# A change to a kernel

A Trainium2 kernel in Tile. Each change is traced through the code before it is run; then its result is given, and at the end why.

## The inputs

From the reference program:

~~~python
D_MODEL = 1024
BATCH = 1
SEQ = 1024
DEPTH = 1
MLA_HEADS = 8
QK_NOPE = 64
QK_ROPE = 32
V_HEAD = 64
Q_LORA = 256
KV_LORA = 128
ROPE_THETA = 10000.0
Q_BLOCK = 128
MLA_WIDTH = MLA_HEADS * V_HEAD
RWKV_HEADS = 8
RWKV_HEAD = 64
RWKV_WIDTH = RWKV_HEADS * RWKV_HEAD
DECAY_LORA = 64
A_LORA = 64
GATE_LORA = 128
GN_EPS = 64e-5
N_BRANCHES = 2
MIX_WIDTH = MLA_WIDTH + RWKV_WIDTH
FFN_HIDDEN = 2816
CONV_WIDTH = 3
NORM_EPS = 1e-6
MLA_COLS = Q_LORA + KV_LORA + QK_ROPE
RWKV_COLS = 3 * RWKV_WIDTH + A_LORA + 2 * DECAY_LORA + 2 * GATE_LORA
GATE_COLS = N_BRANCHES * D_MODEL
IN_COLS = MLA_COLS + RWKV_COLS + GATE_COLS
kernel_name = "hybrid_mla_rwkv7_gated_encoder"
~~~

The reference program's inputs, by name, type and shape:

~~~text
x: float32 [1, 1024, 1024]
positions: int32 [1, 1024]
norm_mix_g: float32 [1, 1024]
w_in: float32 [1, 1024, 4448]
b_gate: float32 [1, 2, 1024]
q_a_norm_g: float32 [1, 256]
kv_a_norm_g: float32 [1, 128]
w_uq: float32 [1, 256, 768]
w_ukv: float32 [1, 128, 1024]
qn_norm_g: float32 [1, 64]
qr_norm_g: float32 [1, 32]
kn_norm_g: float32 [1, 64]
kr_norm_g: float32 [1, 32]
shift_mu: float32 [1, 2, 1984]
w0: float32 [1, 2, 512]
w2: float32 [1, 2, 64, 512]
a0: float32 [1, 512]
a2: float32 [1, 64, 512]
g2: float32 [1, 2, 128, 512]
k_k: float32 [1, 512]
k_a: float32 [1, 512]
r_k: float32 [1, 8, 64]
ln_x_g: float32 [1, 512]
ln_x_b: float32 [1, 512]
w_o: float32 [1, 1024, 1024]
w_merge: float32 [1, 1024, 1024]
norm_ffn_g: float32 [1, 1024]
w_ffn_gate: float32 [1, 1024, 2816]
w_ffn_up: float32 [1, 1024, 2816]
ffn_conv_w: float32 [1, 3, 2816]
ffn_conv_b: float32 [1, 2816]
w_ffn_down: float32 [1, 2816, 1024]
~~~

## The kernel

This version passes the check below. Parts that the changes do not touch are left out, as marked.

~~~python
import math
from contextlib import ExitStack
import numpy as np
import concourse.bass as bass
import concourse.tile as tile
from concourse import mybir
from concourse._compat import with_exitstack
F32 = mybir.dt.float32
R = mybir.dt.float32r
I32 = mybir.dt.int32
AF = mybir.ActivationFunctionType
ALU = mybir.AluOpType
AX_X = mybir.AxisListType.X
PSUM = bass.MemoryType.PSUM
DRAM = bass.MemoryType.DRAM
D = 1024
T = 1024
FFN = 2816
NF = FFN // 128
NCH = 16
C = 64
NPAIR = 4
DECAY = math.exp(-0.5)
GN_EPS = 64e-5
EPS = 1e-6
GROUPS = ((0, 6), (6, 12), (12, 17), (17, 22))
C_ID, C_B64, C_ONE, C_CTR, C_B16, C_MF, C_TI = 0, 128, 256, 384, 512, 640, 768
C_FREQ = 1280
C_EPS = 1281
C_GNE = 1282
C_KKB = 1283
NCONST = 1284
KK_SHIFT = 22
SC_BUFS = 2
NG_A = 8
XORDER = (("w", 0), ("x", 0), ("x", 1), ("w", 1), ("x", 2), ("x", 3), ("m", 0, 0), ("m", 0, 1), ("m", 1, 0), ("m", 1, 1),
          ("m", 0, 2), ("m", 1, 2), ("m", 0, 3), ("m", 1, 3), ("x", 4), ("x", 5), ("x", 6), ("x", 7), ("w", 2),
          *(("m", t, k) for k in range(4, 8) for t in range(2)), *(("m", 2, k) for k in range(8)))
PE_BUFS = 2
PH_BUFS = 5
PL_BUFS = 4
LAG = 4
PROLOGUE = {
    0: ((0, 0, "a0", 9), (0, 0, "a1", 9)), 6: ((0, 0, None, 2),), 7: ((0, 0, None, 2),), 8: ((0, 0, "inv", 9), (0, 1, "b0", 9)),
    10: ((0, 1, "b1", 9),), **{k: ((0, 1, None, 1),) for k in range(14, 20)}, 20: ((0, 1, "sb", 9),), 26: ((0, 0, "u", 9),),
    **{k: ((0, 1, None, 1),) for k in range(28, 32)}, 33: ((1, 0, "a0", 9),),
    38: ((0, 0, "y", 9),), 41: ((0, 0, "t", 9), (1, 0, "a1", 9),),
    **{k: ((1, 0, None, 1),) for k in range(48, 52)}, 52: ((1, 0, "inv", 9),), 60: ((1, 1, "b0", 9),),
}
SLOT = {
    0: ((1, 1, "b1", 9),), **{k: ((1, 1, None, 1),) for k in range(3, 9)}, 9: ((1, 1, "sb", 9),),
    **{k: ((1, 1, None, 1),) for k in range(11, 15)},
    13: ((1, 1, None, 1), (2, 0, "a0", 9), (1, 0, "u", 9)),
    14: ((1, 1, None, 1), (2, 0, "a1", 9),), 15: ((1, 0, "y", 9),), 17: ((1, 0, "t", 9),),
    18: ((2, 0, None, 2),), 19: ((2, 0, None, 2),), 22: ((2, 0, "inv", 9), (2, 1, "b0", 9),),
}
GN_AT = 8
QUOTA = (0.09, 0.205, 0.32, 0.435, 0.55, 0.665, 0.78, 1.0)
CT_BUFS = 2
VSPEC = (
    ("gmix", 8), ("bgate", 16), ("mp", 16), ("mn", 16), ("gqa", 2), ("gkva", 1), ("gqn", 1), ("gkn", 1),
    ("gq1", 1), ("gq2", 1), ("gkr", 1), ("w0f", 4), ("w0b", 4), ("a0", 4), ("kk", 4), ("ka", 4), ("rk", 4),
    ("lng", 4), ("lnb", 4), ("gffn", 8), ("cw0", NF), ("cw1", NF), ("cw2", NF), ("cb", NF),
)
VOFF = {}
_o = 0
for _n, _w in VSPEC:
    VOFF[_n] = _o
    _o += _w
NVEC = _o
T_CQ, T_CKV, T_L1, T_L2, T_GF, T_GB, T_RKV, T_GATE = 0, 2, 3, 4, 5, 6, 7, 19
NT_IN = 35
@with_exitstack
def block_kernel(ctx: ExitStack, tc: tile.TileContext, a):
    nc = tc.nc
    V, S, G = nc.vector, nc.scalar, nc.gpsimd
    mult, add, sub = ALU.mult, ALU.add, ALU.subtract
    H = (slice(0, 64), slice(64, 128))
    NOSYNC = mybir.DependencyInfo(mybir.DependencyClass.NoSync, mybir.DependencyReason.DATA)
    def pool(name, bufs=1, side="left", space=bass.MemoryType.SB):
        return tc.tile_pool(name=name, bufs=bufs, side=side, space=space, reuse_waits="tile")
    def psum(name, bufs=1, side="left"):
        return tc.tile_pool(name=name, bufs=bufs, side=side, space=PSUM, reuse_waits="tile")
    cp = ctx.enter_context(pool("cp"))
    dr = ctx.enter_context(tc.tile_pool(name="dr", bufs=1, space=DRAM))
    SETS = {AF.Exp: "natural_log_exp_and_others", AF.Ln: "natural_log_exp_and_others", AF.Sigmoid: "sigmoid_and_others",
            AF.Tanh: "sigmoid_and_others", AF.Sin: "trig_and_small", AF.Silu: "silu_and_others"}
    cur = {"set": None, "load": None, "group": []}
    def act(out, in_, func, **kw):
        name = SETS.get(func)
        if name is None:
            return S.activation(out, in_, func, **kw)
        if name != cur["set"]:
            ld = S.preload_act_table_set(name)
            for g in cur["group"]:
                tc.add_manual_dep(ld.ins, g.ins.name, NOSYNC, reason="table set order")
            if cur["load"] is not None and not cur["group"]:
                tc.add_manual_dep(ld.ins, cur["load"].ins.name, NOSYNC, reason="table set order")
            cur.update(set=name, load=ld, group=[])
        i = S.activation(out, in_, func, **kw)
        tc.add_manual_dep(i.ins, cur["load"].ins.name, NOSYNC, reason="table set order")
        cur["group"].append(i)
        return i
    cst = cp.tile([128, NCONST], F32, name="cst")
    nc.sync.dma_start(cst, a["consts"])
    vec = cp.tile([128, NVEC], F32, name="vec")
# ... lines 107 to 115 left out
    def vc(name, i=0, rows=slice(0, 128)):
        o = VOFF[name] + i
        return vec[rows, o:o + 1]
    def dt(name, shape):
        return dr.tile(shape, F32, name=name)
    d_gate = [dt(f"d_gate{j}", [128, T]) for j in range(16)]
    d_gl = [dt(f"d_gl{d}", [128, T]) for d in range(2)]
    d_rw = {q: [dt(f"d_{q}{p}", [128, T]) for p in range(NPAIR)]
            for q in ("r", "v", "kk", "x1", "x2", "s0", "s1", "bo")}
    d_qh = [dt(f"d_qh{h}", [96, T]) for h in range(8)]
# ... lines 126 to 131 left out
    d_vl = dt("d_vl", [4, 128, 8, 128])
    d_oa = [dt(f"d_oa{p}", [128, T]) for p in range(NPAIR)]
    d_ob = [dt(f"d_ob{p}", [128, T]) for p in range(NPAIR)]
    def halves(n=T):
        return [slice(i, i + 512) for i in range(0, n, 512)]
    def split(x, hi, lo, eng=None):
        S.copy(hi, x)
        (eng or G).tensor_tensor(out=lo, in0=x, in1=hi.bitcast(F32), op=sub)
    wpool = {}
    def wload(src, n, tag="w"):
        wp = wpool[tag]
        raw = wp.tile([128, n], F32, tag=f"{tag}raw", name=f"{tag}raw")
        nc.sync.dma_start(raw, src)
        hi = wp.tile([128, n], R, tag=f"{tag}hi", name=f"{tag}hi")
        lo = wp.tile([128, n], R, tag=f"{tag}lo", name=f"{tag}lo")
        split(raw, hi, lo)
        return hi, lo
    def mm3(ps, wh, wl, xs, first=True, last=True):
        n = len(xs)
        for k, (xh, xl) in enumerate(xs):
            ws = slice(k * 128, (k + 1) * 128)
            for hs in halves():
                nc.tensor.matmul(ps[:, hs], wh[:, ws], xh[:, hs], start=(first and k == 0), stop=False)
                nc.tensor.matmul(ps[:, hs], wh[:, ws], xl[:, hs], start=False, stop=False)
            for hs in halves():
                nc.tensor.matmul(ps[:, hs], wl[:, ws], xh[:, hs], start=False, stop=(last and k == n - 1))
    def mm32(ps, w, x, first=True, last=True):
        for hs in halves():
            nc.tensor.matmul(ps[:, hs], w, x[:, hs], start=first, stop=last)
    def rsqrt_(out, ss, scale, bias):
        act(out, ss, AF.Ln, scale=scale, bias=bias)
        act(out, out, AF.Exp, scale=-0.5)
    scb_ = ExitStack()
    cbp = scb_.enter_context(pool("cbp"))
    smask = cbp.tile([128, 512], F32, name="smask")
    G.memset(smask, 1.0)
    G.memset(smask.rearrange("p (c t) -> p c t", t=C)[:, :, 0:1], 0.0)
    TTt = [cbp.tile([128, NCH, C], F32, name=f"TT{d}") for d in range(2)]
# ... lines 170 to 176 left out
    rstd = hp.tile([128, T], F32, name="rstd")
    hx = [(hp.tile([128, T], R, name=f"hh{k}"), hp.tile([128, T], R, name=f"hl{k}")) for k in range(8)]
    wpool["w"] = saR.enter_context(pool("wpa", 2, side="right"))
    saL = ExitStack()
    psm = saL.enter_context(psum("psm", 2))
    ap_ = saL.enter_context(pool("ap"))
    cosT, sinT = (ap_.tile([128, T], F32, name=n) for n in ("cosT", "sinT"))
    cqh, cql = (ap_.tile([128, 2, T], R, name=n) for n in ("cqh", "cql"))
    ckh, ckl = (ap_.tile([128, T], R, name=n) for n in ("ckh", "ckl"))
    l1, l2 = (ap_.tile([128, T], F32, name=n) for n in ("l1", "l2"))
    a2w = ap_.tile([128, 512], F32, name="a2w")
    HT = (slice(0, 512), slice(512, 1024))
    def big():
        ps = psA.tile([128, T], F32, tag="b2", name="b2")
        return ps
    def up1():
        return psm.tile([128, 512], F32, tag="up", name="up")
    def ss1():
        return psm.tile([128, 512], F32, tag="ss", name="ss")
    def mmk(outs, wh, wl, x, first, last):
        xh, xl = x
        for o, hs in zip(outs, HT):
            nc.tensor.matmul(o, wh, xh[:, hs], start=first, stop=False)
            nc.tensor.matmul(o, wh, xl[:, hs], start=False, stop=False)
        for o, hs in zip(outs, HT):
            nc.tensor.matmul(o, wl, xh[:, hs], start=False, stop=last)
    cqps = [big(), big()]
    ckps = [up1(), up1()]
    first3 = [[cqps[0][:, hs] for hs in HT], [cqps[1][:, hs] for hs in HT], ckps]
    with pool("xp") as xp:
        xt = [xp.tile([128, T], F32, name=f"xt{k}") for k in range(8)]
        acc = xp.tile([128, T], F32, name="xacc")
        w3 = {}
        def wl3(t):
            w3[t] = wload(a["w_in"][t], 1024)
        def ld(k):
            nc.sync.dma_start(xt[k], a["xT"][k * 128:(k + 1) * 128, :])
            hh, hl = hx[k]
            S.activation(hh, xt[k], AF.Copy, scale=vc("gmix", k))
            V.scalar_tensor_tensor(out=hl, in0=xt[k], scalar=vc("gmix", k), in1=hh.bitcast(F32), op0=mult, op1=sub)
            if k == 0:
                S.activation(acc, xt[0], AF.Square)
            else:
                S.activation(xt[k], xt[k], AF.Square)
                G.tensor_tensor(out=acc, in0=acc, in1=xt[k], op=add)
        def mm(t, k):
            wh, wl = w3[t]
            ws = slice(k * 128, (k + 1) * 128)
            mmk(first3[t], wh[:, ws], wl[:, ws], hx[k], k == 0, k == 7)
        for step in XORDER:
            if step[0] == "w":
                wl3(step[1])
            elif step[0] == "x":
                ld(step[1])
            else:
                mm(step[1], step[2])
        for hs in HT:
            ss = ss1()
            nc.tensor.matmul(ss, ones, acc[:, hs], start=True, stop=True)
            rsqrt_(rstd[:, hs], ss, 1.0 / D, eps)
    tp = saL.enter_context(pool("tp", 3))
    wpool["s"] = saL.enter_context(pool("wps", 2))
    def tt(n, tag="tp", bufs=3, dtype=F32, w=T):
        return tp.tile([128, w], dtype, tag=tag, name=n, bufs=bufs)
    RV = ("rt", "kt", "vt", "at")
    def keep(i, n, dtype=F32):
        return tt(n, RV[i], 1, dtype)
# ... lines 244 to 250 left out
    c0 = ap_.tile([128, 16], F32, name="c0")
    om, on = VOFF["mp"], VOFF["mn"]
    V.tensor_tensor(out=c0, in0=vec[:, om:om + 16], in1=vec[:, on:on + 16], op=add)
    V.tensor_scalar(c0, c0, -1.0, 1.0, op0=mult, op1=add)
    ka1 = ap_.tile([128, 4], F32, name="ka1")
    oka = VOFF["ka"]
    V.tensor_scalar(ka1, vec[:, oka:oka + 4], -1.0, 1.0, op0=mult, op1=add)
    gqs = ap_.tile([128, 3], F32, name="gqs")
    for i, n in enumerate(("gqn", "gq1", "gq2")):
        V.tensor_scalar(gqs[:, i:i + 1], vc(n), 1.0 / math.sqrt(96.0), None, op0=mult)
    def inproj(j, done):
        wh, wl = wload(a["w_in"][j], 1024)
        ps = big()
        for k in range(8):
            ws = slice(k * 128, (k + 1) * 128)
            mmk([ps[:, hs] for hs in HT], wh[:, ws], wl[:, ws], hx[k], k == 0, k == 7)
            if k == 7:
                done(ps)
            yield 1280
    def shift(ps, i, out):
        u = tt("u", "u", 2)
        V.tensor_tensor(out=u, in0=ps, in1=rstd, op=mult)
        S.activation(out, u, AF.Identity, scale=c0[:, i:i + 1])
        V.scalar_tensor_tensor(out=out[:, 1:], in0=u[:, :-1], scalar=vc("mp", i), in1=out[:, 1:], op0=mult, op1=add)
        V.scalar_tensor_tensor(out=out[:, :-1], in0=u[:, 1:], scalar=vc("mn", i), in1=out[:, :-1], op0=mult, op1=add)
    def rotary_tables():
        posi = tp.tile([128, T], I32, tag="tp", name="posi", bufs=3)
        nc.sync.dma_start(posi, a["pos"].to_broadcast([128, T]))
        ang = tt("ang")
        V.tensor_copy(ang, posi)
        V.tensor_scalar(ang, ang, cst[:, C_FREQ:C_FREQ + 1], None, op0=mult)
        magic = 12582912.0
        for dst, off, fin in ((sinT, 0.0, 0.0), (cosT, 0.25, 0.5 * math.pi)):
            kq = tt("kq")
            V.tensor_scalar(kq, ang, 1.0 / (2 * math.pi), off, op0=mult, op1=add)
            V.tensor_scalar(kq, kq, magic, -magic, op0=add, op1=add)
            src = ang
            rest = 2 * math.pi
            for bits in (8, 8, 8, 24):
                if bits == 24:
                    cc = float(np.float32(rest))
                else:
                    m, e = math.frexp(rest)
                    cc = math.ldexp(math.floor(m * 2 ** bits), e - bits)
                rest -= cc
                V.scalar_tensor_tensor(out=dst, in0=kq, scalar=-cc, in1=src, op0=mult, op1=add)
                src = dst
            pi_ = 3.1415925
            if fin:
                V.tensor_scalar(dst, dst, fin, pi_, op0=add, op1=ALU.min)
                V.tensor_scalar(dst, dst, -pi_, None, op0=ALU.max)
            else:
                V.tensor_scalar(dst, dst, pi_, -pi_, op0=ALU.min, op1=ALU.max)
            act(dst, dst, AF.Sin)
    def norm_cq():
        sq = [tt("sq") for _ in range(2)]
        for i in range(2):
            S.activation(sq[i], cqs[i], AF.Square)
        G.tensor_tensor(out=sq[0], in0=sq[0], in1=sq[1], op=add)
        yield 3
        rs = tt("rs")
        for hs in HT:
            ss = ss1()
            nc.tensor.matmul(ss, ones, sq[0][:, hs], start=True, stop=True)
            rsqrt_(rs[:, hs], ss, 1.0 / 256, eps)
        for i in range(2):
            V.scalar_tensor_tensor(out=cqs[i], in0=cqs[i], scalar=vc("gqa", i), in1=rs, op0=mult, op1=mult)
            split(cqs[i], cqh[:, i, :], cql[:, i, :], V)
        yield 1
    def norm_ckv():
        sq = tt("sq")
        S.activation(sq, ckv, AF.Square)
        yield 3
        rs = tt("rs")
        for hs in HT:
            ss = ss1()
            nc.tensor.matmul(ss, ones, sq[:, hs], start=True, stop=True)
            rsqrt_(rs[:, hs], ss, 1.0 / 128, eps)
        V.scalar_tensor_tensor(out=ckv, in0=ckv, scalar=vc("gkva"), in1=rs, op0=mult, op1=mult)
        split(ckv, ckh, ckl, V)
        yield 1
    def key_rope():
        kro = slice(64, 128)
        sq = tt("sqk")
        S.activation(sq[kro, :], l2[kro, :], AF.Square)
        yield 3
        rs = tt("rsk")
        for hs in HT:
            ss = ss1()
            nc.tensor.matmul(ss[kro], cst[kro, C_ONE:C_ONE + 64], sq[kro, hs], start=True, stop=True)
            rsqrt_(rs[kro, hs], ss[kro], 1.0 / 32, eps[kro])
        kr = tt("kr")
        V.scalar_tensor_tensor(out=kr[kro, :], in0=l2[kro, :], scalar=vc("gkr", 0, kro), in1=rs[kro, :], op0=mult, op1=mult)
        yield 1
        A_, B_ = slice(64, 96), slice(96, 128)
        ka, kb = keep(0, "ka"), keep(1, "kb")
        V.tensor_tensor(out=ka[A_, :], in0=kr[A_, :], in1=cosT[A_, :], op=mult)
        V.tensor_tensor(out=kb[A_, :], in0=kr[B_, :], in1=sinT[B_, :], op=mult)
        V.tensor_tensor(out=ka[A_, :], in0=ka[A_, :], in1=kb[A_, :], op=sub)
        V.tensor_tensor(out=ka[B_, :], in0=kr[B_, :], in1=cosT[B_, :], op=mult)
        V.tensor_tensor(out=kb[B_, :], in0=kr[A_, :], in1=sinT[A_, :], op=mult)
        V.tensor_tensor(out=ka[B_, :], in0=ka[B_, :], in1=kb[B_, :], op=add)
        krh, krl = keep(2, "krh", R), keep(3, "krl", R)
        split(ka[kro, :], krh[kro, :], krl[kro, :], V)
        for dst, src in ((d_krh, krh), (d_krl, krl)):
            nc.sync.dma_start(dst[0:16, :], src[64:80, :].bitcast(F32))
            nc.sync.dma_start(dst[16:32, :], src[96:112, :].bitcast(F32))
        yield 0
    def up(ps, wh, wl, xs, hs):
        n = len(xs)
        for k, (xh, xl) in enumerate(xs):
            ws = slice(k * 128, (k + 1) * 128)
            nc.tensor.matmul(ps, wh[:, ws], xh[:, hs], start=(k == 0), stop=False)
            nc.tensor.matmul(ps, wh[:, ws], xl[:, hs], start=False, stop=False)
            nc.tensor.matmul(ps, wl[:, ws], xh[:, hs], start=False, stop=(k == n - 1))
    cqx = [(cqh[:, i, :], cql[:, i, :]) for i in range(2)]
    ckx = [(ckh, ckl)]
    def hnorm(sq, wts, n, ps, gains, outs):
        ss = ss1()
        nc.tensor.matmul(ss, wts, sq, start=True, stop=True)
        rs = tt("rsh", "hs", 4, w=512)
        rsqrt_(rs, ss, 1.0 / n, eps)
        for p_, g, o in zip(ps, gains, outs):
            V.scalar_tensor_tensor(out=o, in0=p_, scalar=g, in1=rs, op0=mult, op1=mult)
    def mla_nope(j, isq):
        xs, src, g, dh, dl = ((cqx, "w_uq", gqs[:, 0:1], d_qh, d_ql), (ckx, "w_uk", vc("gkn"), d_kh, d_kl))[0 if isq else 1]
        wh, wl = wload(a[src][j], 128 * len(xs), "s")
        i0 = 0 if isq else 1
        hi, lo = keep(i0, "hi", R), keep(2 + i0, "lo", R)
        for hs in HT:
            ps = up1()
            up(ps, wh, wl, xs, hs)
            sq = tt("sqh", "hs", 4, w=512)
            S.activation(sq, ps, AF.Square)
            yield 2
            o = tt("oh", "hs", 4, w=512)
            hnorm(sq, b64, 64.0, [ps], [g], [o])
            split(o, hi[:, hs], lo[:, hs], V)
            yield 1
        for dst, src in ((dh, hi), (dl, lo)):
            for i in range(2):
                nc.sync.dma_start(dst[2 * j + i][0:64, :], src[64 * i:64 * i + 64, :].bitcast(F32))
    def mla_rope():
        ws = [wload(a["w_uq"][4 + i], 256, "s") for i in range(2)]
        hi, lo = keep(0, "hi", R), keep(1, "lo", R)
        hi2, lo2 = keep(2, "hi2", R), keep(3, "lo2", R)
        for hs in HT:
            sqs, pss = [], []
            for i in range(2):
                ps = up1()
                up(ps, *ws[i], cqx, hs)
                sq = tt("sqh", "hs", 4, w=512)
                S.activation(sq, ps, AF.Square)
                sqs.append(sq)
                pss.append(ps)
            G.tensor_tensor(out=sqs[0], in0=sqs[0], in1=sqs[1], op=add)
            yield 3
            q1, q2 = (tt("q", "hs", 4, w=512) for _ in range(2))
            hnorm(sqs[0], b16, 32.0, pss, [gqs[:, 1:2], gqs[:, 2:3]], [q1, q2])
            for x, y, op, h_, l_ in ((q1, q2, sub, hi, lo), (q2, q1, add, hi2, lo2)):
                t = tt("t", "ht", 2, w=512)
                o = tt("o", "ht", 2, w=512)
                V.tensor_tensor(out=o, in0=x, in1=cosT[:, hs], op=mult)
                G.tensor_tensor(out=t, in0=y, in1=sinT[:, hs], op=mult)
                V.tensor_tensor(out=o, in0=o, in1=t, op=op)
                split(o, h_[:, hs], l_[:, hs], V)
            yield 2
        for half, (h_, l_) in enumerate(((hi, lo), (hi2, lo2))):
            for dst, src in ((d_qh, h_), (d_ql, l_)):
                for h in range(8):
                    nc.sync.dma_start(dst[h][64 + 16 * half:80 + 16 * half, :], src[16 * h:16 * h + 16, :].bitcast(F32))
    def mla_v():
        raw = tt("uvraw", "tp", 3, w=512)
        nc.sync.dma_start(raw, a["w_uv"])
        wh, wl = (tt(n, "ht", 2, R, w=512) for n in ("uvh", "uvl"))
        split(raw, wh, wl)
        for kt in range(8):
            if kt % 2 == 0:
                hi, lo = keep(kt // 2 % 2, "vhi", R), keep(2 + kt // 2 % 2, "vlo", R)
            ps = up1()
            ks = slice(kt * 128, (kt + 1) * 128)
            nc.tensor.matmul(ps, ckh[:, ks], wh, start=True, stop=False)
            nc.tensor.matmul(ps, ckl[:, ks], wh, start=False, stop=False)
            nc.tensor.matmul(ps, ckh[:, ks], wl, start=False, stop=True)
            js = HT[kt % 2]
            S.copy(hi[:, js], ps)
            V.tensor_tensor(out=lo[:, js], in0=ps, in1=hi[:, js].bitcast(F32), op=sub)
            for dst, src in ((d_vh, hi), (d_vl, lo)):
                nc.sync.dma_start(dst[:, :, kt, :].rearrange("a p c -> p a c"),
                                  src[:, js].bitcast(F32).rearrange("p (a c) -> p a c", a=4))
            yield 0
    rkv = {}
    def rw_done(p, q):
        def done(ps):
            t = keep(q, "rkv"[q] + "t")
            shift(ps, 4 + 4 * q + p, t)
            if q != 1:
                nc.sync.dma_start(d_rw["rkv"[q]][p], t)
            rkv[p, q] = t
        return done
    def rw_prep(p):
        cs = slice(p * 128, (p + 1) * 128)
        w2b = tp.tile([64, 128], F32, tag="w2b", name="w2b", bufs=2)
        nc.sync.dma_start(w2b, a["w_l2"][:, cs])
        at = keep(3, "at")
        for dst, wt, src, bias, key in (
            (at, a2w[0:64, cs], l1[0:64, :], vc("a0", p), None),
            (None, a2w[64:128, cs], l1[64:128, :], vc("w0f", p), "s0"),
            (None, w2b, l2[0:64, :], vc("w0b", p), "s1"),
        ):
            if dst is None:
                dst = tt("sg")
            for hs in HT:
                ps = up1()
                nc.tensor.matmul(ps, wt, src[:, hs], start=True, stop=True)
                act(dst[:, hs], ps, AF.Sigmoid, bias=bias)
                yield 0
            if key:
                nc.sync.dma_start(d_rw[key][p], dst)
        while (p, 1) not in rkv:
            yield 0
        kt = rkv[p, 1]
        sq = tt("sq")
        S.activation(sq, kt, AF.Square, scale=vc("kk", p))
        kf = tt("kf")
        S.activation(kf, at, AF.Identity, scale=vc("ka", p), bias=ka1[:, p:p + 1])
        G.tensor_tensor(out=kf, in0=kf, in1=kt, op=mult)
        for h in range(2):
            nc.sync.dma_start(d_rw[("x2", "x1")[h]][p][H[h], :], kf[H[h], :])
        yield 4
        nr = tt("nr")
        for hs in HT:
            ss = ss1()
            nc.tensor.matmul(ss, b64, sq[:, hs], start=True, stop=True)
            V.tensor_scalar(nr[:, hs], ss, 1e-24, None, op0=ALU.max)
        act(nr, nr, AF.Ln, scale=float(2.0 ** KK_SHIFT))
        act(nr, nr, AF.Exp, scale=-0.5, bias=kkb)
        V.scalar_tensor_tensor(out=nr, in0=kt, scalar=vc("kk", p), in1=nr, op0=mult, op1=mult)
        nc.sync.dma_start(d_rw["kk"][p], nr)
        V.scalar_tensor_tensor(out=at, in0=at, scalar=-1.0, in1=nr, op0=mult, op1=mult)
        for h in range(2):
            nc.sync.dma_start(d_rw[("x1", "x2")[h]][p][H[h], :], at[H[h], :])
        yield 0
        while (p, 0) not in rkv:
            yield 0
        rk = kf
        V.scalar_tensor_tensor(out=rk, in0=rkv[p, 0], scalar=vc("rk", p), in1=kf, op0=mult, op1=mult)
        yield 3
        while (p, 2) not in rkv:
            yield 0
        bo = tt("bo")
        for hs in HT:
            bs = ss1()
            nc.tensor.matmul(bs, b64, rk[:, hs], start=True, stop=True)
            V.tensor_tensor(out=bo[:, hs], in0=bs, in1=rkv[p, 2][:, hs], op=mult)
            yield 0
        nc.sync.dma_start(d_rw["bo"][p], bo)
    def gate_done(j, gp):
        def done(ps):
            for hs in HT:
                gt = gp.tile([128, 512], F32, tag="gt", name="gt", bufs=1)
                V.tensor_tensor(out=gt, in0=ps[:, hs], in1=rstd[:, hs], op=mult)
                nc.sync.dma_start(d_gate[j][:, hs], gt)
        return done
    def gates_gen(j, gp):
        yield from inproj(T_GATE + j, gate_done(j, gp))
    def l1_done(ps):
        shift(ps, 0, l1)
        act(l1[64:128, :], l1[64:128, :], AF.Tanh)
    def l2_done(ps):
        shift(ps, 1, l2)
        act(l2[0:64, :], l2[0:64, :], AF.Tanh)
    def gl_done(d):
        def done(ps):
            gl = tt("gl")
            shift(ps, 2 + d, gl)
            act(gl, gl, AF.Sigmoid)
            nc.sync.dma_start(d_gl[d], gl)
        return done
    def weave(bg, threads, live):
        threads = [t if isinstance(t, tuple) else (False, t) for t in threads]
        run, k = [], 0
        def part():
            while len(run) < live and threads and not (run and threads[0][0]):
                run.append([0, threads.pop(0)[1]])
            for e in run:
                if e[0] <= k:
                    x = next(e[1], None)
                    run.remove(e)
                    if x is not None:
                        e[0] = k + x + 1
                        run.append(e)
                    return True
            return False
        for gen in bg:
            for _ in gen:
                k += 1
                part()
        while run or threads:
            k += 1
            part()
    weave([inproj(T_L2, l2_done), inproj(T_L1, l1_done)], [norm_cq(), norm_ckv()], 1)
    rotary_tables()
    weave([gates_gen(j, tp) for j in range(NG_A)],
          [mla_nope(j, i) for j in range(NPAIR) for i in (True, False)] + [mla_v(), key_rope(), (True, mla_rope())], 2)
    for p in range(NPAIR):
        bg = [inproj(T_RKV + 3 * p + q, rw_done(p, q)) for q in (1, 0, 2)]
        if p == NPAIR - 1:
            bg += [inproj(T_GF + d, gl_done(d)) for d in range(2)]
        weave(bg, [rw_prep(p)], 1)
    saL.close()
    sb = ExitStack()
    pw = sb.enter_context(psum("pw"))
    wk = sb.enter_context(pool("wk"))
    def v3(t):
        return t.rearrange("p (c t) -> p c t", t=C)
    def scb():
        return pw.tile([128, 512], F32, tag="sc", name="sc", bufs=SC_BUFS)
    def ctb():
        return pw.tile([128, 2, C], F32, tag="ct", name="ct", bufs=CT_BUFS)
    DS = (slice(0, 8), slice(8, 16))
    mk = cst[:, C_MF:C_MF + 128]
    mo = mk[:, None, :].to_broadcast([128, 4, 128])
    state = {}
    def half(src):
        t = wk.tile([128, 512], F32, tag="ld", name="ld", bufs=4)
        nc.sync.dma_start(t, src)
        return t
    def dirs(d, t):
        return v3(t if d == 0 else t[:, ::-1])
    def prep_a(p, w, n, q):
        hts = (HT[w], HT[1 - w])
        Pp = wk.tile([128, NCH, C + 1], F32, tag="Pp", name="Pp")
        iP = wk.tile([128, NCH, C], F32, tag="iP", name="iP")
        pin, pex, last = Pp[:, :, 1:65], Pp[:, :, 0:64], Pp[:, :, 64:65]
        G.memset(Pp[:, :, 0:1], 1.0)
        for d in range(2):
            sg = half(d_rw[f"s{d}"][p][:, hts[d]])
            t = sg if d == 0 else sg[:, ::-1]
            V.tensor_tensor_scan(t, smask, t, 0.0, mult, add)
            act(pin[:, DS[d]], dirs(d, sg), AF.Exp, scale=-DECAY)
            act(iP[:, DS[d]], dirs(d, sg), AF.Exp, scale=DECAY)
        pcs = wk.tile([128, NCH], F32, tag="pcs", name="pcs", bufs=3)
        V.tensor_copy(pcs[:, :, None], last)
        q.update(pin=pin, pcs=pcs)
        yield "a0", 0
        BK = wk.tile([128, NCH, 128], F32, tag="BK", name="BK")
        AXk = wk.tile([128, NCH, C], F32, tag="AXk", name="AXk")
# ... lines 599 to 603 left out
        NM = wk.tile([128, NCH, C], F32, tag="NM", name="NM")
        for c0_ in (0, 8):
            ps = scb()
            p3 = ps.rearrange("p (c t) -> p c t", t=C)
            for c in range(8):
                for h, hs in enumerate(H):
                    nc.tensor.matmul(p3[hs, c, :], BK[hs, c0_ + c, H[h]], AXk[hs, c0_ + c, :], start=True, stop=True)
                if c == 3:
                    yield "nm", 650
# ... lines 613 to 615 left out
        dn = dr.tile([2, 2, NCH, 32, 32], F32, tag="dn", name="dn", bufs=2)
# ... lines 617 to 620 left out
        IN = wk.tile([128, 32, 32], F32, tag="iP", name="IN")
# ... lines 622 to 624 left out
        Ti = wk.tile([128, 32, 16], F32, tag="Ti", name="Ti")
        S.copy(Ti, cst[:, C_TI:C_TI + 512].rearrange("p (t j) -> p t j", j=16))
        for s in range(31):
            nt, nj = 31 - s, s // 2 + 1
            tm = wk.tile([128, 32, 16], F32, tag="tm", name="tm")
            t = V.tensor_tensor(out=tm[:, 0:nt, 0:nj], in0=IN[:, s, s + 1:32][:, :, None].to_broadcast([128, nt, nj]),
                            in1=Ti[:, s, 0:nj][:, None, :].to_broadcast([128, nt, nj]), op=mult)
            if s == 0 and "dve" in state:
                tc.add_manual_dep(t.ins, state["dve"].ins.name, NOSYNC, reason="after the recurrence's step")
            V.tensor_tensor(out=Ti[:, s + 1:32, 0:nj], in0=Ti[:, s + 1:32, 0:nj], in1=tm[:, 0:nt, 0:nj], op=add)
        Tq = wk.tile([128, 16, 32], F32, tag="tm", name="Tq")
        S.copy(Tq, Ti.rearrange("p t j -> p j t"))
        dT = dr.tile([2, 2, 16, 2 * NCH, 32], F32, tag="dT", name="dT", bufs=2)
        dU = dr.tile([2, 32, 2 * NCH, 16], F32, tag="dU", name="dU", bufs=2)
# ... lines 639 to 645 left out
        TT = TTt[n % 2]
        U = wk.tile([128, 2, NCH, 16], F32, tag="Ti", name="U")
# ... lines 648 to 654 left out
        Y = wk.tile([128, NCH, 32], F32, tag="tm", name="Y")
        ps = scb()
        p3 = ps.rearrange("p (c q j) -> p c q j", q=2, j=16)
        for c in range(NCH):
            for h in range(2):
                ia, ib = slice(h * 64, h * 64 + 32), slice(h * 64 + 32, h * 64 + 64)
                nc.tensor.matmul(p3[ib, c], NM[ia, c, 32:64], U[ia, :, c, :], start=True, stop=True)
        for h in range(2):
            ib = slice(h * 64 + 32, h * 64 + 64)
            for i in range(2):
                (S.copy if i else V.tensor_copy)(Y[ib].rearrange("p c (j q) -> p c j q", q=2)[:, :, :, i], p3[ib, :, i, :])
        yield "y", 1300
        ps = scb()
        p3 = ps.rearrange("p (c t) -> p c t", t=32)
        for c in range(NCH):
            for h in range(2):
                ia, ib = slice(h * 64, h * 64 + 32), slice(h * 64 + 32, h * 64 + 64)
                nc.tensor.matmul(p3[ia, c], Y[ib, c, :], TT[ib, c, 32:64], start=True, stop=True)
        for h in range(2):
            ia = slice(h * 64, h * 64 + 32)
            (S.copy if h else V.tensor_copy)(TT[ia, :, 32:64], p3[ia])
        q.update(TT=TT)
        yield "t", 1300
    def prep_b(p, w, n, q):
        hts = (HT[w], HT[1 - w])
        rr = [half(d_rw["r"][p][:, hts[d]]) for d in range(2)]
        yield "b0", 0
        own = wk1_[0] if n % 2 else wk0
        AXk, BK = q["AXk"], q["BK"]
        AXr = own.tile([128, NCH, C], F32, tag="AXr", name="AXr")
        for d in range(2):
            V.tensor_tensor(out=AXr[:, DS[d]], in0=dirs(d, rr[d]), in1=q["pin"][:, DS[d]], op=mult)
        vv = own.tile([128, 2, 512], F32, tag="vv", name="vv")
# ... lines 688 to 690 left out
        Er = own.tile([128, NCH, 2, C], F32, tag="Er", name="Er")
        for c0_ in (0, 8):
            p3 = [scb().rearrange("p (c t) -> p c t", t=C) for _ in H]
            for c in range(8):
                for j in range(2):
                    for h, hs in enumerate(H):
                        js = H[j ^ h]
                        nc.tensor.matmul(p3[h][js, c, :], BK[hs, c0_ + c, js], AXr[hs, c0_ + c, :], start=True, stop=True)
            for h in range(2):
                V.tensor_tensor(out=Er[:, c0_:c0_ + 8, h, :], in0=p3[h], in1=mk[:, None, 64:128].to_broadcast([128, 8, C]), op=mult)
            yield "er", 1300
        Ek = own.tile([128, NCH, 2, C], F32, tag="Ek", name="Ek")
        for h, hs in enumerate(H):
            nc.sync.dma_start(Ek[hs, :, h, :], AXk[hs])
        for c0_ in (0, 8):
            ps = scb()
            p3 = ps.rearrange("p (c t) -> p c t", t=C)
            for c in range(8):
                for h, hs in enumerate(H):
                    nc.tensor.matmul(p3[H[1 - h], c, :], BK[hs, c0_ + c, H[1 - h]], AXk[hs, c0_ + c, :], start=True, stop=True)
                if c == 3:
                    yield "ak", 650
# ... lines 713 to 720 left out
        BT = own.tile([128, NCH, 128], F32, tag="BT", name="BT")
# ... lines 722 to 729 left out
    def each():
        return [(d, hs) for d in range(2) for hs in H]
    def chain(w, q, osb):
# ... lines 733 to 735 left out
        def new_rr():
            return wk.tile([128, 2, 2, 2, C], F32, tag="RR", name="RR", bufs=2)
        def values(i, RR):
            ps = scb()
            p3 = ps[:, 0:128].rearrange("p (d v) -> p d v", d=2)
            for d in range(2):
                for h in range(2):
                    nc.tensor.matmul(p3[H[1 - h], d, :], vv[:, d, i * 64:(i + 1) * 64], ctr[:, H[h]], start=(d == 0), stop=(d == 1))
            for h in range(2):
                S.copy(RR[H[1 - h], :, h, :, :], p3[H[1 - h], :, None, :].to_broadcast([64, 2, 2, C]))
        def chunk_out(i, first, RR):
            ct = ctb()
            for d in range(2):
                for h, hs in enumerate(H):
                    nc.tensor.matmul(ct[hs, d, :], RR[:, d, h, 1, :], Er[:, 8 * d + i, h, :], start=(d == 0),
                                     stop=(first and d == 1))
            if not first:
                for d in range(2):
                    for h, hs in enumerate(H):
                        nc.tensor.matmul(ct[hs, d, :], RR[hs, d, h, 0, :], AXr[hs, 8 * d + i, :], start=False, stop=(d == 1))
            S.copy(osb[:, :, i * 64:(i + 1) * 64], ct)
        RR = state["RR"] if w else new_rr()
        values(0, RR)
        yield 0
        for i in range(8):
            fin = w == 1 and i == 7
            first = w == 0 and i == 0
            ct = ctb()
            for d in range(2):
                for h, hs in enumerate(H):
                    ks = H[1 - h] if first else slice(0, 128)
                    nc.tensor.matmul(ct[hs, d, :], Ek[ks, 8 * d + i, h, :], RR[ks, d, h, 0, :], start=(d == 0), stop=(d == 1))
            rh = wk.tile([128, 2, C], F32, tag="rh", name="rh", bufs=2)
            S.copy(rh, ct)
            if o_late is not None:
                chunk_out(*o_late)
            if not first and not fin:
                sm = wk.tile([128, 2, C], F32, tag="sm", name="sm", bufs=2)
# ... lines 774 to 782 left out
            if fin:
                break
            nxt = new_rr()
            if i < 7:
# ... lines 787 to 792 left out
            for h, hs in enumerate(H):
                if first:
                    V.tensor_copy(nxt[hs, :, h, 0, :], ct[hs])
                else:
                    V.tensor_tensor(out=nxt[hs, :, h, 0, :], in0=ct[hs], in1=sm[hs], op=add)
            RR = nxt
# ... lines 799 to 803 left out
    def gnorm(p, w, osb):
        if w == 0:
            state["ob"] = wk.tile([128, T], F32, tag="ob", name="ob")
        ob = state["ob"]
        for d in range(2):
            hs = HT[w ^ d]
            g2 = wk.tile([128, 128], F32, tag="g2", name="g2")
            nc.sync.dma_start(g2, a["g2"][:, d, p * 128:(p + 1) * 128])
            bo = wk.tile([128, 512], F32, tag="gbo", name="gbo")
            nc.sync.dma_start(bo, d_rw["bo"][p][:, hs])
            gl = wk.tile([128, 512], F32, tag="ggl", name="ggl")
            nc.sync.dma_start(gl, d_gl[d][:, hs])
            sq = wk.tile([128, 512], F32, tag="gy", name="gsq", bufs=2)
            S.activation(sq, osb[:, d, :], AF.Square)
            yield 0
            ps = scb()
            nc.tensor.matmul(ps, b64, sq, start=True, stop=True)
            rs = wk.tile([128, 512], F32, tag="grs", name="grs")
            rsqrt_(rs, ps, 1.0 / 64, gneps)
            V.scalar_tensor_tensor(out=rs, in0=osb[:, d, :], scalar=vc("lng", p), in1=rs, op0=mult, op1=mult)
            y = wk.tile([128, 512], F32, tag="gy", name="gy", bufs=2)
            V.scalar_tensor_tensor(out=y, in0=rs if d == 0 else rs[:, ::-1], scalar=vc("lnb", p), in1=bo, op0=add, op1=add)
            yield 853
            ps = scb()
            nc.tensor.matmul(ps, g2, gl, start=True, stop=True)
            if w == 0:
                V.tensor_tensor(out=ob[:, hs], in0=ps, in1=y, op=mult)
            else:
                V.tensor_tensor(out=y, in0=ps, in1=y, op=mult)
                G.tensor_tensor(out=ob[:, hs], in0=ob[:, hs], in1=y, op=add)
# ... lines 834 to 837 left out
    wk1_ = []
    units = [(p, w) for p in range(NPAIR) for w in range(2)]
    qs_ = [{} for _ in units]
    preps = [(prep_a(p, w, n, qs_[n]), prep_b(p, w, n, qs_[n])) for n, (p, w) in enumerate(units)]
    def advance(n, part, until=None, count=1):
        cost = 0
        while n < 8 and count > 0:
            x = next(preps[n][part], None)
            if x is None:
                break
            if x[1]:
                count -= 1
            cost += x[1]
            if x[0] == until:
                break
        return cost
    with pool("gp", 1, side="right") as gp:
        def rest_of_gates():
            for j in range(NG_A, 16):
                yield from gates_gen(j, gp)
        for k, _ in enumerate(rest_of_gates()):
            for n, part, until, count in PROLOGUE.get(k, ()):
                advance(n, part, until, count)
    saR.close()
    pv = sb.enter_context(psum("pv", 1, "right"))
    wk1_.append(sb.enter_context(pool("wk1", side="right")))
    at = sb.enter_context(pool("at", side="right"))
    vh, vl = (at.tile([128, 8, 192], R, name=f"v{x}") for x in "hl")
    qk = [(at.tile([128, T], R, name=f"qh{i}"), at.tile([128, T], R, name=f"kh{i}")) for i in range(2)]
    ql, kl = at.tile([128, T], R, name="ql"), at.tile([128, T], R, name="kl")
# ... lines 868 to 881 left out
    def maxima(h):
        qh, kh = qk[h % 2]
        mx2 = at.tile([128, 8, 2], F32, tag="mx2", name="mx2", bufs=2)
        for qt in range(8):
            for i2, hs in enumerate(halves()):
                ps = pv.tile([128, 512], F32, tag="st", name="mxp", bufs=3)
                nc.tensor.matmul(ps, qh[0:96, qt * 128:(qt + 1) * 128], kh[0:96, hs], start=True, stop=True)
                V.tensor_reduce(out=mx2[:, qt, i2:i2 + 1], in_=ps, axis=AX_X, op=ALU.max)
                yield 213
        mx = at.tile([128, 8], F32, tag="mx", name="mx", bufs=2)
        V.tensor_tensor(out=mx, in0=mx2[:, :, 0], in1=mx2[:, :, 1], op=ALU.max)
        yield 0
        pm = pv.tile([128, 512], F32, tag="st", name="pm", bufs=3)
        nc.tensor.transpose(pm[0:8, 0:128], mx, ident)
        mr = at.tile([8, 128], R, tag="mr", name="mr", bufs=2)
        S.activation(mr, pm[0:8, 0:128], AF.Copy, scale=-1.0)
        dm = dr.tile([8, 128], F32, tag="dm", name="dm", bufs=2)
# ... lines 899 to 901 left out
    def load_h(h):
        qh, kh = qk[h % 2]
        nc.sync.dma_start(qh[0:96, :].bitcast(F32), d_qh[h])
        nc.sync.dma_start(kh[0:64, :].bitcast(F32), d_kh[h])
    def load_l(h, part):
        hs = HT[part]
        nc.sync.dma_start(ql[0:96, hs].bitcast(F32), d_ql[h][:, hs])
        nc.sync.dma_start(kl[0:64, hs].bitcast(F32), d_kl[h][:, hs])
    def load_v(p, part):
        ks = slice(4 * part, 4 * part + 4)
        for dst, src in ((vh, d_vh), (vl, d_vl)):
            for i in range(2):
                nc.sync.dma_start(dst[:, ks, 128 * i:128 * i + 64].bitcast(F32), src[p, :, ks, 64 * i:64 * i + 64])
    def attention():
        load_h(0)
        yield 0
        yield from maxima(0)
        for part in range(2):
            load_l(0, part)
            load_v(0, part)
        late = []
        po = {}
        def values(h, q2, kt, ph, pl):
# ... lines 925 to 928 left out
            if kt == 0:
                po[0] = pv.tile([128, 512], F32, tag="pv", name="po")
            nc.tensor.matmul(po[0], vh[:, kt, vs], ph, start=(kt == 0), stop=False)
            nc.tensor.matmul(po[0], vh[:, kt, vs], pl, start=False, stop=False)
            nc.tensor.matmul(po[0], vl[:, kt, vs], ph, start=False, stop=(kt == 7))
            if kt == 7:
                pc = at.tile([128, 512], F32, tag="pc", name="pc")
                S.copy(pc, po[0])
                rc = at.tile([128, 512], F32, tag="rc", name="rc")
# ... lines 938 to 940 left out
                nc.sync.dma_start(d_oa[p][own, qs], pc[own, :])
            if i == 1 and q2 == 1 and kt % 4 == 3 and p < NPAIR - 1:
                load_v(p + 1, kt // 4)
        for h in range(8):
            qh, kh = qk[h % 2]
            nxt = maxima(h + 1) if h < 7 else iter(())
            done = 0
            for q2 in range(2):
                qs = HT[q2]
                for kt in range(8):
                    ks = slice(kt * 128, (kt + 1) * 128)
                    ps = pv.tile([128, 512], F32, tag="st", name="st", bufs=3)
                    nc.tensor.matmul(ps, kh[:, ks], qh[:, qs], start=True, stop=False)
                    nc.tensor.matmul(ps, kh[:, ks], ql[:, qs], start=False, stop=False)
                    nc.tensor.matmul(ps, kl[:, ks], qh[:, qs], start=False, stop=True)
                    pe = at.tile([128, 512], F32, tag="pe", name="pe", bufs=PE_BUFS)
                    act(pe, ps, AF.Exp)
                    ph = at.tile([128, 512], R, tag="ph", name="ph", bufs=PH_BUFS)
                    S.copy(ph, pe)
                    pl = at.tile([128, 512], R, tag="pl", name="pl", bufs=PL_BUFS)
                    G.tensor_tensor(out=pl, in0=pe, in1=ph.bitcast(F32), op=sub)
                    if q2 == 1 and kt % 4 == 3 and h < 7:
                        load_l(h + 1, kt // 4)
                    cost = 640
                    late.append((h, q2, kt, ph, pl))
                    step = q2 * 8 + kt
                    if step == 0 and h < 7:
                        load_h(h + 1)
                    while done < min(18, 18 * (step - 3) // 9):
                        cost += next(nxt, 0)
                        done += 1
                    yield cost
                    if len(late) > LAG:
                        values(*late.pop(0))
                        yield 640
        while late:
            values(*late.pop(0))
            yield 640
    att = attention()
    ATT = 16 * 213 + 213 + 8 * 16 * 1280 + 7 * 17 * 213
    gn = None
    sent = 0.0
    for u, (p, w) in enumerate(units):
        osb = wk.tile([128, 2, 512], F32, tag="osb", name="osb", bufs=2)
        quota = ATT * QUOTA[u]
        spent = 0.0
        total = quota - sent + (4 * 853 if gn else 0) + (4 * 860 + 4 * 650 + 4 * 430 + 2600 if u < 7 else 0) + (4 * 650 if u < 6 else 0)
        for k, _ in enumerate(chain(w, qs_[u], osb)):
            for dn_, part, until, count in SLOT.get(k, ()):
                spent += advance(u + dn_, part, until, count)
            if gn and k >= GN_AT:
                spent += next(gn, None) or 0
            while spent < total * (k + 1) / 24 and sent < quota:
                x = next(att, None)
                if x is None:
                    break
                sent += x
                spent += x
# ... lines 999 to 1001 left out
        gn = gnorm(p, w, osb)
        next(gn)
    for _ in att:
        next(gn, None)
    for _ in gn:
        pass
# ... lines 1008 to 1012 left out
    def big4():
        return psc.tile([128, T], F32, tag="b4", name="b4")
    xp2 = ctx.enter_context(pool("xp2"))
    x2 = xp2.tile([128, 8, T], F32, name="x2")
    for j in range(8):
        nc.sync.dma_start(x2[:, j, :], a["xT"][j * 128:(j + 1) * 128, :])
    with ExitStack() as sc2:
        op = sc2.enter_context(pool("op", side="right"))
        oh = op.tile([128, 8, T], R, name="oh")
        ol = op.tile([128, 8, T], R, name="ol")
        yp = sc2.enter_context(pool("yp", side="right"))
        yh = yp.tile([128, 8, T], R, name="yh")
        yl = yp.tile([128, 8, T], R, name="yl")
        for i in range(8):
            t = yp.tile([128, T], F32, tag="gt0", name="ld")
            nc.sync.dma_start(t, (d_oa + d_ob)[i])
            split(t, oh[:, i, :], ol[:, i, :], V)
        for j in range(8):
            acc = []
            for br in range(2):
# ... lines 1033 to 1035 left out
                gt = yp.tile([128, T], F32, tag=f"gt{br}", name=f"gt{br}")
                nc.sync.dma_start(gt, d_gate[8 * br + j])
                act(gt, gt, AF.Sigmoid, bias=vc("bgate", 8 * br + j))
                V.tensor_tensor(out=gt, in0=ps, in1=gt, op=mult)
                acc.append(gt)
            V.tensor_tensor(out=acc[0], in0=acc[0], in1=acc[1], op=add)
            split(acc[0], yh[:, j, :], yl[:, j, :], V)
# ... lines 1043 to 1048 left out
    h2h = h2p.tile([128, 8, T], R, name="h2h")
    h2l = h2p.tile([128, 8, T], R, name="h2l")
    fp = ctx.enter_context(pool("fp", side="right"))
    ss = big4()
    for k in range(8):
        sq = fp.tile([128, T], F32, tag="f0", name="sq2", bufs=2)
        S.activation(sq, x2[:, k, :], AF.Square)
        mm32(ss, ones, sq, k == 0, k == 7)
    rs = fp.tile([128, T], F32, tag="f1", name="rs2", bufs=2)
    rsqrt_(rs, ss, 1.0 / D, eps)
    for k in range(8):
        xn = fp.tile([128, T], F32, tag="f0", name="xn2", bufs=2)
# ... lines 1061 to 1063 left out
    sh = fp.tile([128, 6, T], R, name="sh")
    sl = fp.tile([128, 6, T], R, name="sl")
    for gi, (f0, f1) in enumerate(GROUPS):
        for f in range(f0, f1):
# ... lines 1068 to 1073 left out
            cv = fp.tile([128, T], F32, tag="f0", name="cv", bufs=2)
# ... lines 1075 to 1077 left out
            sg = fp.tile([128, T], F32, tag="f1", name="sg2", bufs=2)
# ... lines 1079 to 1082 left out
        for j in range(8):
# ... lines 1084 to 1086 left out
            V.tensor_tensor(out=x2[:, j, :], in0=ps, in1=x2[:, j, :], op=add)
            if gi == len(GROUPS) - 1:
                nc.sync.dma_start(a["outT"][j * 128:(j + 1) * 128, :], x2[:, j, :])
def _consts():
# ... lines 1091 to 1111 left out
def _tiles(w):
    k, n = w.shape
    return np.ascontiguousarray(w.reshape(k // 128, 128, n // 128, 128).transpose(2, 1, 0, 3).reshape(n // 128, 128, k))
def _cols(v):
    return np.asarray(v).reshape(-1, 128).T
def _layout(x):
# ... lines 1118 to 1124 left out
    for p in range(4):
        for q in range(3):
            blocks.append(w[:, m0 + q * 512 + p * 128:m0 + q * 512 + (p + 1) * 128])
    blocks.append(w[:, m0 + 1984:])
    win = _tiles(np.concatenate(blocks, 1))
    uq = g["w_uq"][0].reshape(256, 8, 96)
# ... lines 1131 to 1134 left out
    def sh(m):
        l2 = np.concatenate([m[1664:1728], z])
        t = [m[1536:1664], l2, m[1728:1856], m[1856:1984]]
        return np.stack(t + [m[i * 128:(i + 1) * 128] for i in range(12)], 1)
    kr = g["kr_norm_g"][0]
    z16v = np.zeros(16, f)
    vals = {
        "gmix": _cols(g["norm_mix_g"][0]), "bgate": _cols(g["b_gate"][0].reshape(-1)), "mp": sh(mu[0]), "mn": sh(mu[1]),
        "gqa": _cols(g["q_a_norm_g"][0]), "gkva": _cols(g["kv_a_norm_g"][0]),
        "gqn": _cols(np.tile(g["qn_norm_g"][0], 2)), "gkn": _cols(np.tile(g["kn_norm_g"][0], 2)),
        "gq1": _cols(np.tile(g["qr_norm_g"][0][:16], 8)), "gq2": _cols(np.tile(g["qr_norm_g"][0][16:], 8)),
# ... lines 1146 to 1161 left out
def kernel(**inputs):
    import concourse.bacc as bacc
    from concourse.bass_utils import run_bass_kernel_spmd
    arrays = {k: np.ascontiguousarray(v) for k, v in _layout(inputs).items()}
    nc = bacc.Bacc("TRN2", target_bir_lowering=False, num_devices=1)
    aps = {n: nc.dram_tensor(n, v.shape, mybir.dt.from_np(v.dtype), kind="ExternalInput").ap() for n, v in arrays.items()}
    aps["outT"] = nc.dram_tensor("outT", (D, T), F32, kind="ExternalOutput").ap()
    with tile.TileContext(nc, schedule_with_timeline_sim=True) as tc:
        block_kernel(tc, aps)
    r = run_bass_kernel_spmd(nc, [arrays], core_ids=[0])
    return np.ascontiguousarray(r.results[0]["outT"].T)[None]
~~~

## The check

Each version is built for the chip and then run in the instruction-level simulator with its race detector on. The run must end, and the outputs must be finite and agree with the reference within bounds. A version can fail by a data race, a semaphore race, a deadlock, NaN or inf, wrong values, a read of memory that it has not written, or a refusal by the build. The simulator fills memory that was never written with NaN and refuses most reads of bytes that still belong to an earlier tile. Tile gives a tile its slot at its first write; tiles of one tag take their slots in the order in which the code first writes them, while other ready work may be reordered; a deadlock over slots is found when the kernel is built. The race detector takes semaphore waits and drains, with what follows from them, as order. Queue order serves between TensorE's matmuls and transposes, except in the row-tile case below; on another engine it does not order a compute instruction's write after an earlier compute instruction's read, whatever the distance. It also counts as data races, when nothing orders them, two engines on one PSUM bank and 32-partition quadrant, reads included; two matmuls from different row tiles of one tiling mode into one bank and quadrant; and two Pool instructions in which different Q7 cores both read or both write the same 16 partitions, the cores being counted from each operand's start partition. A wait on an engine's compute instruction covers its earlier compute instructions. Most reads of SBUF or PSUM bytes last written under another tensor's name are refused, padding included.

## Change 1, to the kernel above

~~~diff
--- before.py
+++ after.py
@@ -295,6 +295,7 @@
                 rest -= cc
                 V.scalar_tensor_tensor(out=dst, in0=kq, scalar=-cc, in1=src, op0=mult, op1=add)
                 src = dst
+                yield 1
             pi_ = 3.1415925
             if fin:
                 V.tensor_scalar(dst, dst, fin, pi_, op0=add, op1=ALU.min)
@@ -302,6 +303,7 @@
             else:
                 V.tensor_scalar(dst, dst, pi_, -pi_, op0=ALU.min, op1=ALU.max)
             act(dst, dst, AF.Sin)
+            yield 0
     def norm_cq():
         sq = [tt("sq") for _ in range(2)]
         for i in range(2):
@@ -527,37 +529,35 @@
             act(gl, gl, AF.Sigmoid)
             nc.sync.dma_start(d_gl[d], gl)
         return done
-    def weave(bg, threads, live):
-        threads = [t if isinstance(t, tuple) else (False, t) for t in threads]
-        run, k = [], 0
-        def part():
-            while len(run) < live and threads and not (run and threads[0][0]):
-                run.append([0, threads.pop(0)[1]])
-            for e in run:
-                if e[0] <= k:
-                    x = next(e[1], None)
-                    run.remove(e)
-                    if x is not None:
-                        e[0] = k + x + 1
-                        run.append(e)
-                    return True
-            return False
+    run, todo = [], []
+    clock = [0]
+    def part(live):
+        k = clock[0] = clock[0] + 1
+        while len(run) < live and todo and not (run and todo[0][0]):
+            run.append([0, todo.pop(0)[1]])
+        for e in run:
+            if e[0] <= k:
+                x = next(e[1], None)
+                run.remove(e)
+                if x is not None:
+                    e[0] = k + x + 1
+                    run.append(e)
+                break
+    def weave(bg, threads, live=2):
+        todo.extend(t if isinstance(t, tuple) else (False, t) for t in threads)
         for gen in bg:
             for _ in gen:
-                k += 1
-                part()
-        while run or threads:
-            k += 1
-            part()
-    weave([inproj(T_L2, l2_done), inproj(T_L1, l1_done)], [norm_cq(), norm_ckv()], 1)
-    rotary_tables()
+                part(live)
+    weave([inproj(T_L2, l2_done), inproj(T_L1, l1_done)], [norm_cq(), norm_ckv()], 2)
     weave([gates_gen(j, tp) for j in range(NG_A)],
-          [mla_nope(j, i) for j in range(NPAIR) for i in (True, False)] + [mla_v(), key_rope(), (True, mla_rope())], 2)
+          [mla_nope(j, i) for j in range(NPAIR) for i in (False, True)] + [rotary_tables(), mla_v(), key_rope(), (True, mla_rope())])
     for p in range(NPAIR):
         bg = [inproj(T_RKV + 3 * p + q, rw_done(p, q)) for q in (1, 0, 2)]
         if p == NPAIR - 1:
             bg += [inproj(T_GF + d, gl_done(d)) for d in range(2)]
-        weave(bg, [rw_prep(p)], 1)
+        weave(bg, [(True, rw_prep(p))])
+    while run or todo:
+        part(2)
     saL.close()
     sb = ExitStack()
     pw = sb.enter_context(psum("pw"))
~~~

### Trace

1. Hunks, in order.
 - `rotary_tables` gains `yield 1` after each of the four reduction steps and `yield 0` after each `AF.Sin`. It becomes a generator over tag `tp` (`posi`, `ang`, `kq`, bufs 3), `sinT` and `cosT`.
 - `weave` loses its private `run`, `k` and thread list. `run`, `todo` and `clock` are now shared by all calls, so unfinished threads carry over into the next call.
 - The first weave has live 2 instead of 1. The direct call `rotary_tables()` goes away.
 - The second weave takes the nope threads as (False, True), then `rotary_tables()`, `mla_v()`, `key_rope()`, `(True, mla_rope())`.
 - The pair weaves take `(True, rw_prep(p))` with live 2. A final `while run or todo: part(2)` drains the rest.
 - Tags touched include `tp` (3), `hs` (4), `ht` (2), `rt`/`kt`/`vt`/`at` (1 each), PSUM `up` (2) and `ss` (2). No shape or tile size changes.

2. Python scope. `for n, part, until, count in PROLOGUE.get(k, ())` rebinds the enclosing name `part`. Can `weave` then call an integer? The last `part(2)` stands before `saL.close()`, ahead of that loop, so this closes.

3. First weave, clock 1 to 16. `norm_cq` runs at 1 and yields 3, so it is due at 5. `norm_ckv` runs at 2 and is due at 6. Then cq runs at 5 (due 7), ckv at 6 (due 8), and they end at 7 and 8. Are `cqh` and `ckh` written before the first nope thread reads them? That thread starts at 17, so yes.
 The `tp` order is sq0, sq1, sq(ckv), rs, rs. The fourth tile can take sq1's slot, free after the Pool add. The fifth can take sq0's, free after the second `ones` matmul. Neither release depends on the newer tile.

4. Nope threads, clock 17 on. Each needs five calls, with yields 2, 1, 2, 1. K of pair 0 runs at 17, 20, 22, 25, 27. Q runs at 18, 21, 23, 26, 28. The next pair starts at 29, then 41, and the last occupies 53 to 64. K uses `keep(1)` and `keep(3)`, Q uses `keep(0)` and `keep(2)`. When K of pair 1 begins at 29, K of pair 0 has issued its DMAs at 27. Each thread holds one `up` slot, two in all. Reversing the pair order causes no conflict here.

5. Rotary and `mla_v`, clock 65 on. Rotary runs at 65, 67, 69, 71 (four steps, first table), and 73 gives the clamp and Sin. The second table has steps at 75, 77, 79, 81, then clamp and Sin at 83; it ends at 85. `mla_v` runs at 66, 68, 70, 72, 74, 76, 78, 80 and ends at 82.
 `tp` holds `ang` and one `kq`. `uvraw` takes the slot `posi` gives up after `V.tensor_copy(ang, posi)`, and the second `kq` finds a released slot. This closes.

6. The second weave has 8 gates times 8 yields, 64 parts, so it ends at clock 80. Rotary, `mla_v`, `key_rope` and `mla_rope` are then unfinished and carried over. In the old code they were drained by `while run or threads` before any `T_RKV` projection.
 For pair 0, `todo` becomes `key_rope`, `(True, mla_rope)`, `(True, rw_prep(0))`.

7. Is the rotary table complete before its new readers? `key_rope` joins at 83 and first runs at 84 (yield 3, due 88), then 88 (yield 1, due 90), and at 90 it reads `cosT` and `sinT`. The last table write is at 83. No unwritten read follows. `mla_rope` carries True, waits for an empty `run`, and starts at 92.

8. Background of pair 0. `bg` is q = 1, 0, 2, eight yields each. The first `done` executes just before part 88. It does `t = keep(1, "kt")`, and `shift` writes it with `S.activation(out, u, AF.Identity, ...)`. Tag `kt` has one buffer. Its previous holders are the `mla_v` tiles, finished by 82, so this tile gets the slot.
 q = 0 takes `rt` before part 96 and q = 2 takes `vt` before part 104.

9. What frees the pair 0 `kt` tile? Its readers are in `rw_prep(0)`: `S.activation(sq, kt, AF.Square, ...)`, `G.tensor_tensor(out=kf, in0=kf, in1=kt, op=mult)`, and the `nr` product. q = 1 is not stored to DRAM (`if q != 1`). `rw_prep(0)` is queued behind `mla_rope`, so all three readers come later in the code.

10. At clock 90 `key_rope` runs `ka, kb = keep(0, "ka"), keep(1, "kb")` and writes `kb`. That is the next tile of tag `kt`, so its first write must wait until the tile of step 8 is released. Is that only a delay, since other ready work may overtake? The chain from the release:
 - The `kf` product with `kt` needs `kf`, made by `S.activation(kf, at, AF.Identity, ...)`, so it needs `at`.
 - `at = keep(3, "at")` in `rw_prep(0)` is in tag `at`, one buffer, first written after `krl = keep(3, "krl", R)` of `key_rope` and `lo2` of `mla_rope`.
 - `krl` is written by `split(ka[kro, :], ...)`, and `ka` is formed by `op=sub` and `op=add` with `kb`.
 - `kb` waits for the `kt` tile.
 This is a closed cycle: `kb` → release of `kt` → `kf` → `at` → `krl` → `ka` → `kb`. Reordering cannot break it, since every link is a data dependency or a slot in a one-buffer tag whose first writes keep code order.

11. Does the cycle hang on the exact count 88 against 90? `mla_rope` gives a second one. Its `lo = keep(1, "lo", R)` is first written after clock 92, also behind the `kt` tile. Its `lo2` follows through tag `ht`: the `o` tiles of the first pair are released only after `split` writes `lo`, and the next `o` needs those two buffers. `lo2` in turn precedes `at`. A shift of a few counts leaves this cycle standing.

12. Remaining places. The table-set order in `act` only adds code-order edges and cannot remove the wait. `cosT`/`sinT` accesses get dependencies from Tile wherever they are traced. No PSUM tag gains a holder in these phases: `mla_rope` holds both `up` slots alone, and background projections use `b2`. Lines 244 to 250, which define `cqs` and `ckv`, are left out, and nothing in the cycle rests on them.

13. Weighing. No race, illegal operand, space growth or unwritten read was found. The fault found is the one-buffer tag `kt` taken by pair 0's projection before `key_rope` and `mla_rope` have used it, while its release lies behind both. It holds on every schedule. The forecast is a slot deadlock, found when the kernel is built.

Verdict before the run: it deadlocks (chance of passing: 4 in 100).

### Result

The version deadlocked.

~~~text
DeadlockException: Deadlock detected!
Tile w2b_2352 (needed by I-2353, InstDMACopy from kernel.py::456) is waiting for a slot of tag 'w2b' (without tag= or offset=, a tile's tag is its name) of pool 'tp' (bufs=2); all of that tag's slots are held by w2b_1942, w2b_2140.
Tile kb_1665 (needed by I-1667, InstTensorTensor from kernel.py::350) is waiting for a slot of tag 'kt' of pool 'tp' (bufs=1); all of that tag's slots are held by kt_1627.
Tile rt_1751 (needed by I-1754, InstActivation from kernel.py::273) is waiting for a slot of tag 'rt' (without tag= or offset=, a tile's tag is its name) of pool 'tp' (bufs=1); all of that tag's slots are held by ka_1664.
Tile t_1774 (needed by I-1777, InstTensorTensor from kernel.py::416) is waiting for a slot of tag 'ht' of pool 'tp' (bufs=2); all of that tag's slots are held by o_1768, o_1775.
Tile whi_2091 (needed by I-2093, InstTensorCopy from kernel.py::138) is waiting for a slot of tag 'whi' (without tag= or offset=, a tile's tag is its name) of pool 'wpa' (bufs=2); all of that tag's slots are held by whi_1887, whi_2005.
Tile wraw_2253 (needed by I-2254, InstDMACopy from kernel.py::144) is waiting for a slot of tag 'wraw' (without tag= or offset=, a tile's tag is its name) of pool 'wpa' (bufs=2); all of that tag's slots are held by wraw_2089, wraw_2173.
Tile up_1965 (needed by I-1966, InstMatmult from kernel.py::467) is waiting for a slot of tag 'up' (without tag= or offset=, a tile's tag is its name) of pool 'psm' (bufs=2); all of that tag's slots are held by up_1945, up_1955.
If the tiles on a line above must be live at the same time, raise bufs= for their tag or give some of them another tag.
  line 1169, in kernel: with tile.TileContext(nc, schedule_with_timeline_sim=True) as tc:
~~~

## Trying a fix

Steps 10 and 11 found this fault: kt_1627 is pair 0's projection, kb_1665 is `key_rope`'s waiting tile, and t_1774 with o_1768 and o_1775 is `mla_rope`'s stall. The repair traces all earlier queued threads before `rw_done` takes its one-buffer tile, keeping the shared queue.

~~~diff
--- before.py
+++ after.py
@@ -445,4 +445,6 @@
     def rw_done(p, q):
         def done(ps):
+            while todo:
+                part(2)
             t = keep(q, "rkv"[q] + "t")
             shift(ps, 4 + 4 * q + p, t)
~~~

`rw_prep(p)` is last in `todo` and carries True, so an empty `todo` means that `key_rope`, `mla_rope` and every earlier `rw_prep` have ended. All readers of the old `kt` then precede its next tile. The loop ends, since earlier pairs' `rkv` entries exist. The remaining risk is the later interleaving of `gl` with `rw_prep(3)` in the three `tp` buffers; a count there finds a releasable slot. Chance of passing: 88 in 100.

The patched version passed the check.

The run confirms that the build and check no longer meet the deadlock; the patched version was not run on a chip. The patch cures the fault: `while todo:` traces `key_rope` and `mla_rope` before pair 0's tile. It gives up part of the carry-over, since each `rw_prep(p)` is also traced to its end before the next pair's first tile.

## Why change 1 failed

The rule that decides the case is from the check's description of Tile: tiles of one tag are first written in code order. A one-buffer tile that is taken early therefore holds back each later one in its tag, even where its own readers need the later one first.

Before the change, `while run or threads` emptied each weave before the next, so `key_rope` and `mla_rope` had used tag `kt` before pair 0's projection asked for it. The build stopped, so there was no program to run.

The trace in hindsight. Steps 6 and 8 to 10 decided it, and the clock values 80, 84, 88, 90 and 92 recount correctly.

Step 11 is false in one link: "the next `o` needs those two buffers". The message shows that `o_1775` already has a slot, and that `t_1774` is what waits. The second cycle survives, since that `o` is completed from `t` before `lo2` is written.

Step 8's "takes `rt` before part 96" holds as code order only: `rt_1751` never got the slot, which `ka_1664` held. Step 12's remark on what lines 244 to 250 define was a guess, and nothing rested on it. Step 6 is false in one detail: the old code did not drain the rotary work by `while run or threads`, but called `rotary_tables()` directly before the second weave. The cycle does not rest on that.

To carry over. When queued generator threads may outlive the loop that started them, list for each tag the tiles in new code order, and check that the release of the tiles that hold its slots does not depend, by data or through the slots of another tag, on a later tile of that tag. A release that only stands later in the code, with no such dependency and nothing else that fixes it behind the waiting tile (a manual schedule, an order edge, a barrier), is a delay and not a deadlock. A one-buffer tag is the tightest case, since one tile fills it.
